# Two modulated transformer blocks with attention, pooling, convolution and Fourier mixing

A Trainium2 kernel in raw Bass, and a series of changes to it. Each change is traced through the code, then its result is given.

Weight tiles carry a running number `n` and alternate between two slots: the sync engine loads `WF`, the GpSimd engine splits it into `WH` and `WL`, and the tensor engine forms three products per tile in `acc`. For most tiles the scalar engine evacuates `acc` to `EV`, and the vector engine finishes the tile in SBUF. The semaphores `w_in`, `w_split`, `acc_done`, `acc_read` and `post_done` order these stages, while `Steps` lets an engine wait for its own earlier instructions by count. The rounds of the first attention also compute modulation columns in `bank7`, which `ada_out` reads and counts on `ada_read`. The four-trip Fourier loop passes data between the tensor, scalar and vector engines with `fold_ready`, `chan_done`, `vw_ready`, `seq_done`, `sb_ready`, `y_ready` and `brh_ready`.

## The inputs

The reference program's inputs, by name, type and shape:

~~~text
x: float32 [1, 1024, 1024]
c: float32 [1, 1024]
w_ada: float32 [1, 1024, 6144]
b_ada: float32 [1, 6144]
norm1_g: float32 [1, 1024]
w_in: float32 [1, 1024, 1280]
q_norm_g: float32 [1, 64]
k_norm_g: float32 [1, 64]
w_pool: float32 [1, 4, 128, 128]
pool_scale: float32 [1, 512]
w_out: float32 [1, 1024, 1024]
norm2_g: float32 [1, 1024]
w_up: float32 [1, 1024, 5632]
conv_w: float32 [1, 3, 5632]
conv_b: float32 [1, 5632]
w_down: float32 [1, 2816, 1024]
c_2: float32 [1, 1024]
ctx_2: float32 [1, 256, 1024]
c_ctx_2: float32 [1024]
norm_g_2: float32 [1, 1024]
w_ada_2: float32 [1, 1024, 3072]
b_ada_2: float32 [1, 3072]
w_in_2: float32 [1, 1024, 8192]
b_in_2: float32 [1, 8192]
w_conv_2: float32 [1, 3, 512]
b_conv_2: float32 [1, 512]
rpb_2: float32 [1, 8, 15, 31]
w_br_a_2: float32 [1, 512, 1024]
w_br_f_2: float32 [1, 512, 1024]
w_br_c_2: float32 [1, 512, 1024]
w_out_2: float32 [1, 1024, 1024]
final_g_2: float32 [1024]
~~~

## The kernel

This version passes the check below. Parts that the changes do not touch are left out, as marked.

~~~python
import math
from contextlib import ExitStack, contextmanager
import numpy as np
import concourse.bass as bass
from concourse import mybir
F32 = mybir.dt.float32
F32R = mybir.dt.float32r
ACT = mybir.ActivationFunctionType
ALU = mybir.AluOpType
AX = mybir.AxisListType
P = 128
D = 1024
T = 1024
KD = D // P
TT = T // P
HALF = 512
HD = 64
NQ, NKV = 8, 2
FF = 2816
FC = FF // P
GROUPS = (8, 8, 6)
POOL_W = (2, 4, 8, 16)
GRID = 64
ROWS = T // GRID
CTX = 256
KH, KW, QW = 8, 32, 16
NLOC = 12 * KW
NB = GRID // QW
EPS = 1e-6
NEG = -1e30
FEW = 16
KCS = [min(max(n * QW - 8, 0), GRID - KW) for n in range(NB)]
KIND = [0, 1, 1, 2]
SCALE = HD ** -0.5
NKEY = NLOC + CTX
NCH = 4 * NB + 2
NDFT = 2 * 4 * HALF + 2 * P + HALF
N_IN, N_OUT1 = 0, 14
MIXES = {8: 0, 10: 1, 12: 2, 13: 3}
POOLS = {6: 0, 7: 1, 9: 2, 11: 3}
N_UP, N_DOWN = [], []
# ... lines 42 to 47 left out
N_F = N_ATT2 + 16
N_GF = N_F + 8
N_GC = N_GF + 16
N_A = N_GC + 16
N_GA = N_A + 16
N_OUT2 = N_GA + 16
N_ALL = N_OUT2 + KD
_VECS = [("b_ada", 48), ("norm1_g", 8), ("pool_scale", 4), ("norm2_g", 8), ("conv_w", 132), ("conv_b", 44),
         ("b_ada_2", 24), ("norm_g_2", 8), ("b_in_2", 64), ("w_conv_2", 12), ("b_conv_2", 4), ("final_g_2", 8),
         ("c", 8), ("c_2", 16), ("q_norm_g", 1), ("k_norm_g", 1)]
VCOL, NVEC = {}, 0
# ... lines 59 to 61 left out
_CONSTS = [("ident", 128), ("headmean", 128), ("rot", 128), ("headsel", 2), ("one", 1), ("eps", 1), ("zero", 1), ("edge", 64)]
CCOL, NCONST = {}, 0
# ... lines 64 to 66 left out
class Steps:
    def __init__(self, eng, sem):
        self.eng, self.sem, self.done, self.before = eng, sem, 0, 0
    def did(self, ins):
        ins.then_inc(self.sem, 1)
        self.done += 1
    def settle(self):
        self.eng.wait_ge(self.sem, self.before + self.done)
    @contextmanager
    def loop(self, count, each):
        first = self.done
        with self.eng.Fori(0, count) as it:
            self.before = it * each
            yield it
        assert self.done - first == each, (self.done - first, each)
        self.before, self.done = 0, first + count * each
def build(nc, A, out):
    ctx = ExitStack()
    with ctx:
        BASE = 16512
        def at(name, kb, shape, dt=F32):
            return nc.alloc_sbuf_tensor_at(name, shape, dt, offset=BASE + int(kb * 1024))
        def sem(name):
            return ctx.enter_context(nc.semaphore(name))
        XT = at("XT", 0, [P, KD, T])
        QN = at("QN", 0, [P, 4, T])
        KN = at("KN", 16, [P, T])
        VN = at("VN", 20, [P, T])
        ROPE1 = at("ROPE1", 24, [P, T])
        ROPE2 = at("ROPE2", 28, [P, T])
        KHI = at("KHI", 24, [P, T], F32R)
        KLO = at("KLO", 28, [P, T])
        QST = [at(f"QST{s}", 24 + 4 * s, [P, NQ, P], F32R) for s in range(2)]
        HH = at("HH", 32, [P, KD, T], F32R)
        HL = at("HL", 64, [P, KD, T], F32R)
        SQ = [at(f"SQ{s}", 64 + 4 * s, [P, T]) for s in range(2)]
        PTH = at("PTH", 32, [P, TT, 4, P], F32R)
        PTL = at("PTL", 48, [P, TT, 4, P], F32R)
        EX = [at(f"EX{s}", 64 + 4 * s, [P, T]) for s in range(2)]
        VTOK = at("VTOK", 72, [P, TT, NKV, P], F32R)
        AR = [at(f"AR{s}", 80 + 4 * s, [P, KD, P]) for s in range(2)]
        QH = at("QH", 88, [P, 4, P], F32R)
        QL = at("QL", 90, [P, 4, P])
        OT = at("OT", 92, [P, 4, P])
        OTMP = at("OTMP", 94, [P, HALF])
        WADA = at("WADA", 96, [P, 4, KD, 4 * P])
        MH = at("MH", 96, [P, KD, T], F32R)
        ML = at("ML", 128, [P, KD, T], F32R)
        COS = at("COS", 96, [P, T])
        SIN = at("SIN", 100, [P, T])
        PLH = at("PLH", 104, [P, T], F32R)
        PLL = at("PLL", 108, [P, T], F32R)
        PAD = 8
        UP = at("UP", 128, [P, T + 2 * PAD])
        WINS = [at("WIN0", 132.5, [P, T + 2 * PAD]), at("WIN1", 137, [P, T + 2 * PAD])]
        GH = at("GH", 96, [P, 8, T], F32R)
        GL = at("GL", 128, [P, 8, T], F32R)
        CX = at("CX", 152, [P, KD, CTX])
        SQC = at("SQC", 120, [P, KD, CTX])
        HCH = at("HCH", 120, [P, KD, CTX], F32R)
        HCL = at("HCL", 152, [P, KD, CTX], F32R)
        BIAS = [at(f"BIAS{j}", 9 * j, [P, 6, NLOC]) for j in range(2)]
        VTOK2 = at("VTOK2", 18, [P, NCH, P])
        DG = [at(f"DG{s}", 27 + 0.5 * s, [P, P]) for s in range(2)]
# ... lines 131 to 134 left out
        SZ = at("SZ", 137, [P, T])
        VT2 = at("VT2", 141, [P, NB * ROWS * KW + CTX])
        CBF = at("CBF", 96, [P, 4, T])
        DFT = at("DFT", 0, [P, NDFT])
        VW = at("VW", 20, [P, 8, P])
        VROW = at("VROW", 24, [P, P])
        FE = at("FE", 25, [P, HALF + 1])
        FO = at("FO", 27.25, [P, HALF])
        SB = at("SB", 29.25, [P, HALF])
        ALT = at("ALT", 31.25, [P, 4])
        BRH = at("BRH", 128, [P, 4, T], F32R)
        BRL = at("BRL", 144, [P, 4, T], F32R)
        CBL = at("CBL", 96, [P, 4, T], F32R)
        CBH = at("CBH", 112, [P, 4, T], F32R)
        S = at("S", 0, [P, KD, T])
        SL = at("SL", 0, [P, KD, T], F32R)
        SH = at("SH", 96, [P, KD, T], F32R)
        XT2 = at("XT2", 32, [P, KD, T])
        WF = [at(f"WF{s}", 160 + 4 * s, [P, KD, P]) for s in range(2)]
        WH = [at(f"WH{s}", 168 + 4 * s, [P, KD, P], F32R) for s in range(2)]
        WL = [at(f"WL{s}", 176 + 4 * s, [P, KD, P], F32R) for s in range(2)]
        EV = [at(f"EV{s}", 184 + 4 * s, [P, T]) for s in range(2)]
        CV = [at(f"CV{s}", 192 + 4 * s, [P, T]) for s in range(2)]
        KSH = at("KSH", 184, [P, NKV, T], F32R)
        KSL = at("KSL", 192, [P, NKV, T], F32R)
        VEC = at("VEC", 200, [P, NVEC])
        CON = at("CON", 200 + 1.5625, [P, NCONST])
# ... lines 162 to 169 left out
        SD = at("SD", small + 0.59375, [P, TT])
        RS = at("RS", small + 0.625, [P, TT])
        QSD = at("QSD", small + 0.65625, [P, TT, NQ])
        RSP = at("RSP", small + 0.90625, [P, TT, NQ])
        RSN = at("RSN", small + 1.15625, [P, TT, NQ])
        MX = at("MX", small + 1.40625, [P, 8])
        NBI = at("NBI", small + 1.4375, [P, 8])
        SUM = at("SUM", small + 1.46875, [P, 8])
        RC = at("RC", small + 1.5, [P, 8])
        BQ8 = at("BQ8", small + 1.53125, [P, 8])
        def vec(name, j=0, w=1):
            c = VCOL[name] + j
            return VEC[:, c:c + w] if isinstance(j, int) else VEC[:, bass.ds(c, w)]
        def con(name, w, j=0):
            return CON[:, CCOL[name] + j:CCOL[name] + j + w]
        ident, one, eps, zero = con("ident", P), con("one", 1), con("eps", 1), con("zero", 1)
        acc = ctx.enter_context(nc.psum_tensor("acc", [P, 2, T], F32))
        turn = ctx.enter_context(nc.psum_tensor("turn", [P, T], F32))
        bank6 = ctx.enter_context(nc.psum_tensor("bank6", [P, HALF], F32))
        bank7 = ctx.enter_context(nc.psum_tensor("bank7", [P, HALF], F32))
# ... lines 190 to 232 left out
        def _(sp):
            def load_w(n, slot, name, index, k, first=False):
                if not first:
                    sp.wait_ge(w_split, n - 1)
                sp.dma_start(WF[slot][:, 0:k, :], A[name][index, :, :].rearrange("p (k n) -> p k n", n=P)
                             if isinstance(index, int) else
                             A[name][bass.ds(index, 1), :, :].rearrange("a p (k n) -> (a p) k n", n=P)
                             ).then_inc(w_in[slot], 16)
# ... lines 241 to 254 left out
            for n in range(2, N_OUT1 + 2):
                if n in MIXES:
                    load_w(n, n % 2, "w1", MIXES[n], 1)
                else:
                    load_w(n, n % 2, "w8", w8, KD)
                    w8 += 1
            sp.wait_ge(acc_done, N_OUT1)
            sp.wait_ge(hl_ready, KD)
            with sp.Fori(0, 4) as it:
# ... lines 264 to 272 left out
            with sp.Fori(0, 3) as it:
                for s in range(2):
                    load_w(it * 2 + (N_OUT1 + 2 + s), s, "w8", it * 2 + (w8 + s), KD)
            w8 += 6
            for g, gk in enumerate(GROUPS):
                with sp.Fori(0, gk) as it:
                    for s in range(2):
                        load_w(it * 2 + (N_UP[g] + s), s, "w8", it * 2 + (w8 + s), KD)
                w8 += 2 * gk
                if g == 2:
                    sp.wait_ge(acc_done, N_UP[2])
                    sp.dma_start(CX[:, :, :], A["ctxT"].rearrange("k p t -> p k t")).then_inc(cx_in, 16)
                name, first = ("w8", w8) if gk == KD else ("w6", 0)
                with sp.Fori(0, 4) as it:
                    for s in range(2):
                        load_w(it * 2 + (N_DOWN[g] + s), s, name, it * 2 + (first + s), gk)
                if gk == KD:
                    w8 += KD
            for s in range(2):
                load_w(N_ATT2 + s, s, "w8", w8 + s, KD)
            sp.wait_ge(post_done, N_ATT2)
            sp.dma_start(out.rearrange("k p t -> p k t"), XT[:, :, :]).then_inc(x_saved, 16)
            sp.wait_ge(x_saved, 16)
            sp.wait_ge(xn_ready, 3 * KD)
            for j in range(2):
                sp.dma_start(BIAS[j][:, :, :], A["bias"][j]).then_inc(bias_in[j], 16)
            for s in range(2):
                load_w(N_ATT2 + 2 + s, s, "w8", w8 + 2 + s, KD)
# ... lines 301 to 320 left out
            def gate_weights(n0, w8, w4):
                with sp.Fori(0, KD) as it:
                    load_w(it * 2 + n0, 0, "w8", it + w8, KD)
                    load_w(it * 2 + (n0 + 1), 1, "w4", it + w4, 4)
# ... lines 325 to 333 left out
            for s in range(2):
                load_w(N_OUT2 + s, s, "w8", w8 + s, KD)
            sp.wait_ge(acc_done, N_OUT2 - 1)
            sp.dma_start(XT2[:, :, :], out.rearrange("k p t -> p k t")).then_inc(x_back, 16)
            with sp.Fori(1, 4) as it:
# ... lines 339 to 345 left out
        def _(pool):
            steps = Steps(pool, pool_step)
            def split_w(n, slot, k, first=False):
                pool.wait_ge(w_in[slot], (n - slot) * 8 + 16)
                if not first:
                    pool.wait_ge(acc_done, n - 1)
                f, h = WF[slot][:, :, :].rearrange("p k n -> p (k n)"), WH[slot][:, :, :].rearrange("p k n -> p (k n)")
                pool.tensor_tensor(h[:, 0:FEW], f[:, 0:FEW], zero.to_broadcast([P, FEW]), ALU.add).then_inc(w_hi, 1)
                pool.tensor_scalar(h[:, FEW:k * P], f[:, FEW:k * P], 1.0, 1.0, ALU.mult, ALU.mult).then_inc(w_hi, 1)
                pool.wait_ge(w_hi, n * 2 + 2)
# ... lines 356 to 382 left out
        def _(pe):
            def gemm(n, slot, hi, lo, k_n=KD, ready=None, context=None):
                pe.wait_ge(w_split, n + 1)
                if not isinstance(n, int) or n >= 2:
                    pe.wait_ge(acc_read, n - 1)
                for k in range(k_n):
                    if ready is not None:
                        pe.wait_ge(ready, hl_base[0] + k + 1)
                    for w, x in ((WH, hi), (WH, lo), (WL, hi)):
                        for c in range(2):
                            last = pe.matmul(acc[:, slot, HALF * c:HALF * c + HALF], w[slot][:, k, :],
                                             x[:, k, HALF * c:HALF * c + HALF],
                                             start=(k == 0 and w is WH and x is hi), stop=(k == k_n - 1 and w is WL))
                if context is not None:
                    for k in range(k_n):
                        for w, x in ((WH, HCH), (WH, HCL), (WL, HCH)):
                            last = pe.matmul(context[:, 0:CTX], w[slot][:, k, :], x[:, k, :],
                                             start=(k == 0 and w is WH and x is HCH), stop=(k == k_n - 1 and w is WL))
                last.then_inc(acc_done, 1)
            hl_base = [0]
            def stats(q, k, first, last, nt=TT):
# ... lines 404 to 409 left out
            def slot_of(k):
                return k % 2 if isinstance(k, int) else slot_now[0]
# ... lines 412 to 453 left out
            for n in range(N_OUT1):
                if n in MIXES:
# ... lines 456 to 459 left out
                    for w, x in ((WH, PLH), (WH, PLL), (WL, PLH)):
                        for c in range(2):
                            mm = pe.matmul(acc[:, n % 2, HALF * c:HALF * c + HALF], w[n % 2][:, 0, :],
                                           x[:, HALF * c:HALF * c + HALF],
                                           start=(w is WH and x is PLH), stop=(w is WL))
                    mm.then_inc(acc_done, 1)
                else:
                    gemm(n, n % 2, HH, HL, ready=hl_ready if n == 0 else None)
# ... lines 468 to 472 left out
                mm = pe.transpose(turn[:, P * t:P * t + P], VN[:, P * t:P * t + P], ident)
            mm.then_inc(vt_done, 1)
            pe.wait_ge(kst_act, 4)
            pe.wait_ge(kst_dve, 4)
            pe.wait_ge(acc_read, N_OUT1)
            pe.wait_ge(vl_ready, 1)
            def ada_tile(it, j):
                s, h = j // 7, j % 7
                if j == 0:
                    pe.wait_ge(ada_read, it * 4 + 1)
                pe.wait_ge(ada_in[j % 2], it * 112 + 16 * (j // 2 + 1))
                for k in range(KD):
                    if h < 4:
                        mm = pe.matmul(bank7[:, 16 + 32 * s + h:17 + 32 * s + h], AR[j % 2][:, k, :], SC1[:, k:k + 1],
                                       start=(k == 0), stop=(k == KD - 1))
                    else:
                        c = 16 + 32 * s + 4 + 2 * (h - 4)
                        mm = pe.matmul(bank7[:, c:c + 2], AR[j % 2][:, k, :], SC2[:, k, :],
                                       start=(k == 0), stop=(k == KD - 1))
                mm.then_inc(ada_done, 1)
# ... lines 493 to 533 left out
            def residual_tiles(q, n0, hi, lo, k_n, with_stats):
                def pair(it, first):
                    for s in range(2):
                        gemm(it * 2 + (n0 + s), s, hi, lo, k_n)
                        if with_stats and not (first and s == 0):
                            slot_now[0] = 1 - s
                            stats(q, it * 2 + (s - 1), first and s == 1, False)
                pair(0, True)
                with pe.Fori(1, 4) as it:
                    pair(it, False)
                if with_stats:
                    stats(q, KD - 1, False, True)
            residual_tiles(1, N_OUT1, MH, ML, KD, True)
            spread_rs(1)
            for g, gk in enumerate(GROUPS):
# ... lines 549 to 551 left out
                with pe.Fori(1, gk) as it:
                    for s in range(2):
                        gemm(it * 2 + (N_UP[g] + s), s, HH, HL)
                pe.wait_ge(post_done, N_UP[g] + 2 * gk)
                if g == 2:
                    pe.wait_ge(csq_ready, 1)
# ... lines 558 to 639 left out
            pe.wait_ge(o2_ready, 64)
            pe.wait_ge(dft_in, 16)
            COS_T, SIN_T = DFT[:, 0:4 * HALF], DFT[:, 4 * HALF:8 * HALF]
            COS_C, SIN_C = DFT[:, 8 * HALF:8 * HALF + P], DFT[:, 8 * HALF + P:8 * HALF + 2 * P]
            SIGNS = DFT[0:1, 8 * HALF + 2 * P:NDFT]
            with pe.Fori(0, 4) as it:
                n = it * 2 + N_F
                gemm(n, 0, HH, HL)
                pe.wait_ge(fold_ready, it + 1)
                pe.wait_ge(y_ready, it * 2 + 1)
                for f, c, o in ((FE, COS_C, 0), (FO, SIN_C, HALF)):
                    for t in range(4):
                        pe.matmul(turn[:, o + P * t:o + P * t + P], f[:, P * t:P * t + P], c, start=True, stop=True)
                pe.matmul(bank6[0:1, 0:P], FE[:, HALF:HALF + 1], COS_C, start=True, stop=True)
                pe.matmul(bank6[:, P:P + 1], COS_C, ALT[:, 2:3], start=True, stop=True).then_inc(chan_done, 1)
                gemm(n + 1, 1, HH, HL)
                pe.wait_ge(vw_ready, it * 2 + 2)
                for t in range(4):
                    pe.matmul(bank7[:, :], VW[:, t, :], COS_T[:, HALF * t:HALF * t + HALF], start=(t == 0), stop=False)
                pe.matmul(bank7[:, :], VROW[0:1, :], SIGNS, start=False, stop=True)
                for t in range(4):
                    mm = pe.matmul(bank6[:, :], VW[:, 4 + t, :], SIN_T[:, HALF * t:HALF * t + HALF], start=(t == 0), stop=(t == 3))
                mm.then_inc(seq_done, 1)
            def gates(n0, hi, lo, sem_, value):
                with pe.Fori(0, KD) as it:
                    gemm(it * 2 + n0, 0, HH, HL)
                    pe.wait_ge(sem_, value)
                    gemm(it * 2 + (n0 + 1), 1, hi, lo, 4)
# ... lines 668 to 677 left out
        def _(act):
            steps = Steps(act, act_step)
            def evac_wait(n):
                act.wait_ge(acc_done, n + 1)
                if not isinstance(n, int) or n >= 2:
                    act.wait_ge(post_done, n - 1)
            def square(q, k, slot, src):
                if not isinstance(k, int) or q * KD + k >= 2:
                    act.wait_ge(sq_used, q * KD + k - 1)
                act.activation(SQ[slot][:, :], src, ACT.Square).then_inc(sq_ready, 1)
            def root(q, nt=TT):
                act.wait_ge(sq_used, q * KD + KD)
                act.activation(SD[:, 0:nt], bank6[:, 0:nt], ACT.Sqrt, bias=eps, scale=1.0 / D).then_inc(sd_ready, 1)
# ... lines 691 to 700 left out
            steps.did(act.activation(SC2[:, :, :], VEC[:, VCOL["c_2"]:VCOL["c_2"] + 16].rearrange("p (k a) -> p k a", a=2),
                                     ACT.Silu))
            act.activation(SC1[:, :], vec("c", 0, KD), ACT.Silu).then_inc(silu_ready, 1)
            act.wait_ge(x_in, 16)
            for k in range(KD):
# ... lines 706 to 709 left out
            def pool_first(g):
                act.wait_ge(pooled, g + 1)
                if g > 0:
                    act.wait_ge(acc_done, [8, 10, 12, 13][g - 1] + 1)
                act.activation(PLH[:, :], UP[:, PAD:PAD + T], ACT.Copy).then_inc(plh_ready, 1)
            for n in range(N_OUT1):
# ... lines 716 to 719 left out
                elif n in MIXES:
                    g = MIXES[n]
                    act.activation(EV[slot][:, :], src, ACT.Copy, scale=vec("pool_scale", g)).then_inc(acc_read, 1)
                    act.wait_ge(acc_read, n + 1)
                    act.activation(MH[:, 4 + g, :], EV[slot][:, :], ACT.Copy).then_inc(mixh_ready, 1)
# ... lines 725 to 751 left out
            vdst = VTOK[:, :, :, :].rearrange("p t v d -> p (t v) d")
            act.wait_ge(acc_done, N_OUT1)
            act.wait_ge(kst_act, 4)
            act.activation(vdst[:, :, 0:HD], vt, ACT.Copy).then_inc(vh_ready, 1)
# ... lines 756 to 766 left out
                def turned(u):
                    act.wait_ge(pt_done, it * 16 + (u + 1))
                    if u % 4 == 0 and u > 0:
                        act.wait_ge(pv_done, it * 4 + u // 4)
                    act.activation(PTH[:, :, u % 4, :], turn[:, :].rearrange("p (k q) -> p k q", q=P), ACT.Copy
                                   ).then_inc(pth_ready, 1)
                def gather_o(b):
                    act.wait_ge(pv_done, it * 4 + (b + 1))
                    if b > 0:
                        act.wait_ge(o_ready, it * 4 + b)
                    act.activation(OTMP[0:64, :], bank6[64:128, :], ACT.Copy).then_inc(otmp_ready, 1)
                    if b % 2 == 1:
                        act.wait_ge(o_ready, it * 4 + (b + 1))
                        act.activation(MH[:, 0:4, bass.ds(it * 256 + 128 * (b // 2), P)], OT[:, :, :], ACT.Copy
                                       ).then_inc(mh_ready, 1)
# ... lines 782 to 798 left out
            def residual_tiles(q, n0, gate, with_stats, stream=XT):
                with act.Fori(0, 4) as it:
                    for s in range(2):
                        n = it * 2 + (n0 + s)
                        evac_wait(n)
                        act.activation(EV[s][:, :], acc[:, s, :], ACT.Copy,
                                       scale=gate(it * 2 + s)).then_inc(acc_read, 1)
                        if with_stats:
                            act.wait_ge(post_done, n + 1)
                            square(q, it * 2 + s, s, stream[:, bass.ds(it * 2 + s, 1), :])
# ... lines 809 to 811 left out
            for g, gk in enumerate(GROUPS):
# ... lines 813 to 828 left out
                if g == 2:
                    act.wait_ge(cx_in, 16)
                    act.activation(SQC[:, :, :], CX[:, :, :], ACT.Square).then_inc(csq_ready, 1)
                    act.wait_ge(cstat_done, 1)
                    act.activation(SD[:, 0:2], bank6[:, 16:18], ACT.Sqrt, bias=eps, scale=1.0 / D).then_inc(csd_ready, 1)
# ... lines 834 to 840 left out
            act.wait_ge(ch_ready, KD)
            act.activation(HCH[:, :, :], CX[:, :, :], ACT.Copy).then_inc(hch_ready, 1)
            def b_in(j):
                return vec("b_in_2", j)
            with act.Fori(0, 4) as it:
                n, u0 = it * 4 + N_ATT2, it * 16
                act.wait_ge(acc_done, n + 1)
                steps.did(act.activation(K2[:, 0:T], acc[:, 0, :], ACT.Identity, bias=b_in(it + 28)))
                act.activation(K2[:, T:], bank7[:, 0:CTX], ACT.Identity, bias=b_in(it + 28)).then_inc(acc_read, 1)
                act.wait_ge(acc_done, n + 2)
                v = acc[:, 1, :].rearrange("p (r c) -> p r c", c=GRID)
                for b in range(NB):
                    dst = VT2[:, HALF * b:HALF * b + HALF].rearrange("p (r c) -> p r c", c=KW)
                    act.activation(dst, v[:, :, KCS[b]:KCS[b] + KW], ACT.Identity, bias=b_in(it + 32))
                act.activation(VT2[:, NB * HALF:], bank6[:, 0:CTX], ACT.Identity, bias=b_in(it + 32)).then_inc(acc_read, 1)
                act.wait_ge(acc_done, n + 3)
                for half in range(2):
                    src = acc[:, 0, HALF * half:HALF * half + HALF].rearrange("p (r n c) -> p n r c", n=NB, c=QW)
# ... lines 859 to 861 left out
                def values_by_key(b, c0, c1):
                    act.wait_ge(vt2_done, it * 3 + (b + 1))
                    act.activation(VTOK2[:, c0:c1, :], turn[:, 0:P * (c1 - c0)].rearrange("p (c d) -> p c d", d=P), ACT.Copy
                                   ).then_inc(vtok2_ready, 1)
                act.wait_ge(x_saved, 16)
                values_by_key(0, 0, 8)
                act.wait_ge(acc_done, n + 4)
                act.activation(SZ[:, :], acc[:, 1, :], ACT.Silu, bias=b_in(it + 36)).then_inc(acc_read, 1)
                values_by_key(1, 8, 16)
                values_by_key(2, 16, 18)
                def turned(u):
                    act.wait_ge(pt2_done, u0 + (u + 1))
                    if u >= 2:
                        act.wait_ge(pv2_done, u0 + (u - 1))
                    act.activation(PT2[u % 2][:, :], turn[:, 0:NKEY], ACT.Copy).then_inc(pt2_ready, 1)
# ... lines 877 to 884 left out
                turned(15)
                act.wait_ge(pv2_done, u0 + 16)
            act.wait_ge(o2_ready, 64)
            act.activation(CBH[:, :, :], CBF[:, :, :], ACT.Copy).then_inc(cbh_ready, 1)
            with act.Fori(0, 4) as it:
                n = it * 2 + N_F
                evac_wait(n)
                act.activation(EV[0][:, :], acc[:, 0, :], ACT.Identity, bias=b_in(it + 16)).then_inc(acc_read, 1)
                act.wait_ge(chan_done, it + 1)
                act.activation(VW[:, :, :], turn[:, :].rearrange("p (c d) -> p c d", d=P), ACT.Copy).then_inc(vw_ready, 1)
                act.activation(VROW[0:1, :], bank6[0:1, 0:P], ACT.Copy)
                act.activation(ALT[:, 3:4], bank6[:, P:P + 1], ACT.Copy).then_inc(vw_ready, 1)
                evac_wait(n + 1)
                act.activation(EV[1][:, :], acc[:, 1, :], ACT.Silu, bias=b_in(it + 20)).then_inc(acc_read, 1)
                act.wait_ge(seq_done, it + 1)
                act.activation(SB[:, :], bank6[:, :], ACT.Copy).then_inc(sb_ready, 1)
                act.wait_ge(y_ready, it * 2 + 3)
                act.activation(BRH[:, bass.ds(it, 1), :], CV[1][:, :], ACT.Copy).then_inc(brh_ready, 1)
            def gates(n0, b0, last=False):
                with act.Fori(0, KD) as it:
                    n = it * 2 + n0
                    evac_wait(n)
                    act.activation(EV[0][:, :], acc[:, 0, :], ACT.Sigmoid, bias=b_in(it + b0)).then_inc(acc_read, 1)
                    evac_wait(n + 1)
                    act.activation(EV[1][:, :], acc[:, 1, :], ACT.Copy).then_inc(acc_read, 1)
                    if last:
                        act.wait_ge(sums_ready, it + 1)
                        act.activation(SH[:, bass.ds(it, 1), :], S[:, bass.ds(it, 1), :], ACT.Copy).then_inc(sh_ready, 1)
            gates(N_GF, 56 - 8)
            gates(N_GC, 56)
            with act.Fori(0, 4) as it:
                n = it * 4 + N_A
                for j, (s, b0, fn) in enumerate(((0, 0, ACT.Identity), (1, 8, ACT.Identity), (0, 4, ACT.Identity),
                                                 (1, 12, ACT.Silu))):
                    evac_wait(n + j)
                    act.activation(EV[s][:, :], acc[:, s, :], fn, bias=b_in(it + b0)).then_inc(acc_read, 1)
                act.wait_ge(y_ready, it + 10)
                act.activation(BRH[:, bass.ds(it, 1), :], CV[0][:, :], ACT.Copy).then_inc(brh_ready, 1)
            gates(N_GA, 40, last=True)
            residual_tiles(3, N_OUT2, lambda k: MOD2[:, bass.ds(k + 16, 1), 0], True, XT2)
            root(3)
        @block.vector
        def _(dve):
            steps = Steps(dve, dve_step)
            def link(ins):
                steps.did(ins)
                steps.settle()
            def invert(q, nt=TT):
                dve.wait_ge(sd_ready, q + 1)
                dve.reciprocal(RS[:, 0:nt], SD[:, 0:nt]).then_inc(rs_ready, 1)
            def normed(q, src, hh, hl, w=T):
                dve.wait_ge(rb_done, q + 1)
                def second(k):
                    dve.wait_ge(hh_ready, q * KD + k + 1)
                    dve.tensor_tensor(hl[:, k, :], CV[k % 2][:, 0:w], hh[:, k, :].bitcast(F32), ALU.subtract
                                      ).then_inc(hl_ready, 1)
                for k in range(KD):
                    if k >= 2:
                        dve.wait_ge(hf_ready, q * KD + k - 1)
                    dve.tensor_tensor(EV[k % 2][:, 0:w], src(k), turn[:, 0:w], ALU.mult).then_inc(xn_ready, 1)
                    if k > 0:
                        second(k - 1)
                second(KD - 1)
            invert(0)
            dve.wait_ge(mod1_done, 4)
            dve.tensor_tensor(MOD1[:, 0:16], bank7[:, 0:16], vec("b_ada", 0, 16), ALU.add).then_inc(ada_read, 1)
            dve.wait_ge(ada_read, 1)
            dve.scalar_tensor_tensor(out=A1[:, :], in0=MOD1[:, 8:16], scalar=1.0, in1=vec("norm1_g", 0, KD), op0=ALU.add,
                                     op1=ALU.mult).then_inc(mods_ready, 1)
            normed(0, lambda k: XT[:, k, :], HH, HL)
            dve.wait_ge(rope_in, 32)
            for b in (UP, *WINS):
                steps.did(dve.memset(b[:, 0:PAD], 0.0))
                steps.did(dve.memset(b[:, PAD + T:], 0.0))
            steps.settle()
            def rope(n, m):
# ... lines 961 to 965 left out
                if m == 0:
                    dve.wait_ge(ksd_ready, 1)
                    link(dve.reciprocal(CV[1][:, :], CV[1][:, :]))
                dve.wait_ge(acc_read, n + 1)
                steps.did(dve.tensor_tensor(ROPE1[:, :], e[:, :], COS[:, :], ALU.mult))
                dve.wait_ge(rot_done, m + 1)
                link(dve.tensor_tensor(ROPE2[:, :], turn[:, :], SIN[:, :], ALU.mult))
                if m == 0:
                    link(dve.tensor_tensor(ROPE1[:, :], ROPE1[:, :], ROPE2[:, :], ALU.add))
                    dve.tensor_tensor(dst, ROPE1[:, :], CV[1][:, :], ALU.mult).then_inc(post_done, 1)
                else:
                    dve.tensor_tensor(dst, ROPE1[:, :], ROPE2[:, :], ALU.add).then_inc(post_done, 1)
            def windows(n, g):
                dve.wait_ge(acc_read, n + 1)
# ... lines 980 to 1002 left out
            def mix_second(n, g):
                dve.wait_ge(mixh_ready, g + 1)
                dve.tensor_tensor(ML[:, 4 + g, :], EV[n % 2][:, :], MH[:, 4 + g, :].bitcast(F32), ALU.subtract
                                  ).then_inc(post_done, 1)
# ... lines 1007 to 1033 left out
            with steps.loop(4, 22) as it:
# ... lines 1035 to 1042 left out
                def turned(u):
                    dve.wait_ge(pth_ready, it * 16 + (u + 1))
                    dve.tensor_tensor(PTL[:, :, u % 4, :], turn[:, :].rearrange("p (k q) -> p k q", q=P),
                                      PTH[:, :, u % 4, :].bitcast(F32), ALU.subtract).then_inc(ptl_ready, 1)
                def gather_o(b):
                    dve.wait_ge(otmp_ready, it * 4 + (b + 1))
                    if b % 2 == 0 and b > 0:
                        dve.wait_ge(ml_ready, it * 2 + b // 2)
                    g = b % 2
                    o = bank6[0:64, :].rearrange("p (i j q) -> p i j q", j=2, q=P)
                    m = OTMP[0:64, :].rearrange("p (i j q) -> p i j q", j=2, q=P)
                    link(dve.tensor_tensor(OT[0:64, 2 * g:2 * g + 2, :], o[:, :, 0, :], m[:, :, 0, :], ALU.add))
                    dve.tensor_tensor(OT[64:128, 2 * g:2 * g + 2, :], o[:, :, 1, :], m[:, :, 1, :], ALU.add).then_inc(o_ready, 1)
                    if g == 1:
                        dve.wait_ge(mh_ready, it * 2 + (b // 2 + 1))
                        sl = bass.ds(it * 256 + 128 * (b // 2), P)
                        dve.tensor_tensor(ML[:, 0:4, sl], OT[:, :, :], MH[:, 0:4, sl].bitcast(F32), ALU.subtract
                                          ).then_inc(ml_ready, 1)
                def ada_out(s):
# ... lines 1062 to 1064 left out
                    dve.tensor_tensor(MOD1[:, bass.ds(b1, 4)], bank7[:, c:c + 4], vec("b_ada", b1, 4), ALU.add
                                      ).then_inc(ada_read, 1)
                    dve.tensor_tensor(MOD2[:, bass.ds(b2, 3), :], bank7[:, c + 4:c + 10].rearrange("p (a b) -> p a b", b=2),
                                      vec("b_ada_2", b2, 3).unsqueeze(2).to_broadcast([P, 3, 2]), ALU.add).then_inc(ada_read, 1)
                for u in range(16):
                    j = u % 2
                    dve.wait_ge(scores_done, it * 16 + (u + 1))
                    link(dve.tensor_reduce(MX[:, j:j + 1], acc[:, j, :], AX.X, ALU.max))
                    dve.tensor_tensor(NBI[:, j:j + 1], MX[:, j:j + 1],
                                      RSN[:, :, :].rearrange("p t h -> p (t h)")[:, bass.ds(it * 16 + u, 1)], ALU.mult
# ... lines 1075 to 1079 left out
                    if u == 15:
                        ada_out(0)
                        ada_out(1)
                    dve.wait_ge(exp_done, it * 16 + (u + 1))
                    if u >= 2:
                        dve.wait_ge(p_ready, it * 16 + (u - 1))
                    dve.reciprocal(RC[:, j:j + 1], SUM[:, j:j + 1]).then_inc(rc_ready, 1)
                turned(15)
                gather_o(3)
                dve.wait_ge(ada_read, it * 4 + 5)
                dve.wait_ge(ml_ready, it * 2 + 2)
            link(dve.scalar_tensor_tensor(out=A2[:, :], in0=MOD1[:, 32:40], scalar=1.0, in1=vec("norm2_g", 0, KD), op0=ALU.add,
                                          op1=ALU.mult))
            for v in range(2):
                link(dve.scalar_tensor_tensor(out=A3[:, :, v], in0=MOD2[:, 8:16, v], scalar=1.0, in1=vec("norm_g_2", 0, KD),
                                              op0=ALU.add, op1=ALU.mult))
            def residual_tiles(n0, arrivals=None, stream=XT):
                def pair(it):
                    for s in range(2):
                        if arrivals:
                            dve.wait_ge(arrivals[2 * it + s], 16)
                        dve.wait_ge(acc_read, it * 2 + (n0 + s + 1))
                        x = stream[:, 2 * it + s, :] if isinstance(it, int) else stream[:, bass.ds(it * 2 + s, 1), :]
                        dve.tensor_tensor(x, x, EV[s][:, :], ALU.add).then_inc(post_done, 1)
                if arrivals:
                    for it in range(4):
                        pair(it)
                else:
                    with dve.Fori(0, 4) as it:
                        pair(it)
# ... lines 1110 to 1112 left out
            def shifted(s, f):
                link(dve.scalar_tensor_tensor(out=CV[s][:, 1:T], in0=EV[s][:, 0:T - 1], scalar=vec("conv_w", f), in1=CV[s][:, 1:T],
                                              op0=ALU.mult, op1=ALU.add))
                return dve.scalar_tensor_tensor(out=CV[s][:, 0:T - 1], in0=EV[s][:, 1:T], scalar=vec("conv_w", f + 88),
                                                in1=CV[s][:, 0:T - 1], op0=ALU.mult, op1=ALU.add)
# ... lines 1118 to 1143 left out
            dve.wait_ge(hch_ready, 1)
            dve.tensor_tensor(HCL[:, :, :], CX[:, :, :], HCH[:, :, :].bitcast(F32), ALU.subtract).then_inc(hcl_ready, 1)
            with steps.loop(4, 32) as it:
                n, u0 = it * 4 + N_ATT2, it * 16
# ... lines 1148 to 1155 left out
                def diagonal(u):
                    dve.wait_ge(exp2_done, u0 + (u + 1))
                    dve.reciprocal(RC[:, u % 2:u % 2 + 1], SUM[:, u % 2:u % 2 + 1]).then_inc(rc_ready, 1)
                    dve.wait_ge(rc_ready, u0 + (64 + u + 1))
                    dve.tensor_scalar(DG[u % 2][:, :], ident, RC[:, u % 2:u % 2 + 1], None, ALU.mult).then_inc(dg_ready, 1)
                def gather(u):
# ... lines 1162 to 1166 left out
                    def grid(x):
                        return x[rows, HALF * half:HALF * half + HALF].rearrange("p (r c) -> p r c", c=GRID)[:, :, QW * c:QW * c + QW]
                    branch = CBF[rows, bass.ds(it, 1), :].rearrange("p a t -> p (a t)")
                    dve.tensor_tensor(branch[:, HALF * half:HALF * half + HALF].rearrange("p (r c) -> p r c", c=GRID)
                                      [:, :, QW * c:QW * c + QW],
                                      (bank6, bank7)[u % 2][rows, 0:P].rearrange("p (r c) -> p r c", c=QW), grid(SZ), ALU.mult
                                      ).then_inc(o2_ready, 1)
                for u in range(16):
# ... lines 1175 to 1177 left out
                    diagonal(u)
                gather(14)
                gather(15)
                dve.wait_ge(o2_ready, u0 + 16)
                dve.tensor_copy(MX[:, 6:7], eps).then_inc(post_done, 4)
                dve.wait_ge(post_done, n + 4)
            dve.wait_ge(cbh_ready, 1)
            dve.tensor_tensor(CBL[:, :, :], CBF[:, :, :], CBH[:, :, :].bitcast(F32), ALU.subtract).then_inc(cbl_ready, 1)
            dve.wait_ge(dft_in, 16)
            dve.tensor_copy(FO[:, 0:1], zero).then_inc(y_ready, 1)
            with steps.loop(4, 5) as it:
                n = it * 2 + N_F
                u = EV[0]
                dve.wait_ge(acc_read, n + 1)
                steps.did(dve.tensor_tensor(FE[:, 1:HALF], u[:, 1:HALF], u[:, T - 1:HALF:-1], ALU.add))
                steps.did(dve.tensor_tensor(FO[:, 1:HALF], u[:, 1:HALF], u[:, T - 1:HALF:-1], ALU.subtract))
                steps.did(dve.tensor_copy(FE[:, 0:HALF + 1:HALF], u[:, 0:HALF + 1:HALF]))
                pairs = u[:, :].rearrange("p (t a) -> p a t", a=2)
                link(dve.tensor_reduce(ALT[:, 0:2], pairs, AX.X, ALU.add))
                dve.tensor_tensor(ALT[:, 2:3], ALT[:, 0:1], ALT[:, 1:2], ALU.subtract).then_inc(fold_ready, 1)
                dve.tensor_copy(MX[:, 6:7], eps).then_inc(post_done, 1)
                dve.wait_ge(sb_ready, it + 1)
                y = CV[0]
                dve.tensor_tensor(y[:, 0:HALF], bank7[:, :], SB[:, :], ALU.subtract)
                dve.tensor_tensor(y[:, HALF + 1:T], bank7[:, HALF - 1:0:-1], SB[:, HALF - 1:0:-1], ALU.add).then_inc(y_ready, 1)
                steps.did(dve.tensor_copy(y[:, HALF:HALF + 1], ALT[:, 3:4]))
                dve.wait_ge(y_ready, it * 2 + 2)
                steps.settle()
                dve.wait_ge(acc_read, n + 2)
                dve.tensor_tensor(CV[1][:, :], y[:, :], EV[1][:, :], ALU.mult).then_inc(y_ready, 1)
                dve.wait_ge(brh_ready, it + 1)
                dve.tensor_tensor(BRL[:, bass.ds(it, 1), :], CV[1][:, :], BRH[:, bass.ds(it, 1), :].bitcast(F32), ALU.subtract
                                  ).then_inc(post_done, 1)
                dve.wait_ge(post_done, n + 2)
            with dve.Fori(0, KD) as it:
                dve.wait_ge(acc_read, it * 2 + (N_GF + 2))
                dve.tensor_tensor(S[:, bass.ds(it, 1), :], EV[0][:, :], EV[1][:, :], ALU.mult).then_inc(post_done, 2)
            def gates(n0, last=False):
                with steps.loop(KD, 1) as it:
                    s = S[:, bass.ds(it, 1), :]
                    dve.wait_ge(acc_read, it * 2 + (n0 + 2))
                    link(dve.tensor_tensor(CV[0][:, :], EV[0][:, :], EV[1][:, :], ALU.mult))
                    if last:
                        dve.tensor_tensor(s, s, CV[0][:, :], ALU.add).then_inc(sums_ready, 1)
                        dve.wait_ge(sh_ready, it + 1)
                        dve.tensor_tensor(SL[:, bass.ds(it, 1), :], s, SH[:, bass.ds(it, 1), :].bitcast(F32), ALU.subtract
                                          ).then_inc(post_done, 2)
                    else:
                        dve.tensor_tensor(s, s, CV[0][:, :], ALU.add).then_inc(post_done, 2)
                    dve.wait_ge(post_done, it * 2 + (n0 + 2))
            dve.wait_ge(post_done, N_GC)
            gates(N_GC)
            with steps.loop(4, 5) as it:
# ... lines 1231 to 1234 left out
                def tap(i):
                    return vec("w_conv_2", it + 4 * i)
# ... lines 1237 to 1244 left out
                dve.wait_ge(acc_read, n + 4)
                dve.tensor_tensor(CV[0][:, :], CV[0][:, :], EV[1][:, :], ALU.mult).then_inc(y_ready, 1)
                dve.wait_ge(brh_ready, it + 5)
                steps.did(dve.tensor_tensor(BRL[:, bass.ds(it, 1), :], CV[0][:, :], BRH[:, bass.ds(it, 1), :].bitcast(F32),
# ... lines 1249 to 1260 left out
def tiles_of(w):
    i, o = w.shape
    return np.ascontiguousarray(w.reshape(i // P, P, o // P, P).transpose(2, 1, 0, 3)).reshape(o // P, P, -1)
def cols_of(v):
    return np.asarray(v).reshape(-1, P).T
def layout(x):
# ... lines 1267 to 1293 left out
    def in_turn(names, count):
        return w2[[col[name] + i for i in range(count) for name in names]]
# ... lines 1296 to 1319 left out
    pos = np.stack([np.repeat(np.arange(ROWS), GRID), np.tile(np.arange(GRID), ROWS)]).astype(np.float32)
# ... lines 1321 to 1341 left out
    dft = np.concatenate([rows(np.cos(ang_t)), rows(np.sin(ang_t)), np.cos(ang_c) * norm, np.sin(ang_c) * norm,
                          np.tile(1.0 - 2.0 * (t % 2), (P, 1))], axis=1).astype(np.float32)
# ... lines 1344 to 1351 left out
def kernel(**inputs):
# ... lines 1353 to 1356 left out
    aps = {name: nc.dram_tensor(f"in_{name}", a.shape, mybir.dt.from_np(a.dtype), kind="ExternalInput").ap()
           for name, a in arrays.items()}
    out = nc.dram_tensor("out_xT", (KD, P, T), F32, kind="ExternalOutput").ap()
# ... lines 1360 to 1363 left out
~~~

## The check

Each version is built for the chip and then run in the instruction-level simulator with its race detector on. The run must end, and the outputs must be finite and agree with the reference within bounds. A version can fail by a data race (a PSUM bank conflict among them), a semaphore race, a deadlock, NaN or inf, wrong values, a read of memory that it has not written, or a refusal by the build. The simulator fills memory that was never written with NaN and refuses most reads of bytes that still belong to an earlier tile.

## Change 1, to the kernel above

~~~diff
--- before.py
+++ after.py
@@ -891,6 +891,7 @@
                 evac_wait(n)
                 act.activation(EV[0][:, :], acc[:, 0, :], ACT.Identity, bias=b_in(it + 16)).then_inc(acc_read, 1)
                 act.wait_ge(chan_done, it + 1)
+                act.wait_ge(seq_done, it)
                 act.activation(VW[:, :, :], turn[:, :].rearrange("p (c d) -> p c d", d=P), ACT.Copy).then_inc(vw_ready, 1)
                 act.activation(VROW[0:1, :], bank6[0:1, 0:P], ACT.Copy)
                 act.activation(ALT[:, 3:4], bank6[:, P:P + 1], ACT.Copy).then_inc(vw_ready, 1)
@@ -1086,7 +1087,7 @@
                     dve.reciprocal(RC[:, j:j + 1], SUM[:, j:j + 1]).then_inc(rc_ready, 1)
                 turned(15)
                 gather_o(3)
-                dve.wait_ge(ada_read, it * 4 + 5)
+                dve.wait_ge(ada_read, it * 4 + 4)
                 dve.wait_ge(ml_ready, it * 2 + 2)
             link(dve.scalar_tensor_tensor(out=A2[:, :], in0=MOD1[:, 32:40], scalar=1.0, in1=vec("norm2_g", 0, KD), op0=ALU.add,
                                           op1=ALU.mult))
@@ -1184,7 +1185,7 @@
             dve.wait_ge(cbh_ready, 1)
             dve.tensor_tensor(CBL[:, :, :], CBF[:, :, :], CBH[:, :, :].bitcast(F32), ALU.subtract).then_inc(cbl_ready, 1)
             dve.wait_ge(dft_in, 16)
-            dve.tensor_copy(FO[:, 0:1], zero).then_inc(y_ready, 1)
+            steps.did(dve.tensor_copy(FO[:, 0:1], zero))
             with steps.loop(4, 5) as it:
                 n = it * 2 + N_F
                 u = EV[0]
~~~

The change adds a `seq_done` wait before the `VW` copy, lowers the vector engine's `ada_read` wait by one, and moves the `FO[:, 0:1]` copy's increment from `y_ready` to `dve_step`. Two things are to be checked: whether the last `MOD2` write is complete before `A3` is computed, and whether every `y_ready` wait can be reached by increments that do not depend on it.

`ada_read` gets 1 from the first `MOD1` add and 4 per round, so round `it` ends at `it * 4 + 5`, and its last increment is `ada_out(1)`'s `MOD2` add. Behind that add stand the `RC` reciprocal, `turned(15)`, `gather_o(3)` and the linked `A2` instruction, all on the vector engine. The wait that `link` makes on the later `A2` instruction covers that add, so `A3` reads finished data. The added `act.wait_ge(seq_done, it)` asks for 0 in trip 0.

`y_ready` now enters the Fourier loop at 0, and `pe.wait_ge(y_ready, it * 2 + 1)` asks for 1. The first increment is the second `y` add, behind `sb_ready` at 1. The scalar engine raises `sb_ready` only past `act.wait_ge(chan_done, it + 1)`, and `chan_done` comes from a `bank6` matmul behind the tensor engine's stopped wait. The three engines wait on each other. The vector engine's own wait for `it * 2 + 2` has only one increment ahead of it, a second fault that is never reached.

Verdict: it deadlocks.

Result: the version deadlocked.

~~~text
DeadlockException: Deadlock detected!
simulate(): machine quiescent with 45 timeline(s) still parked — deadlock:
  core 0 I-1332: parked on SemWait { wait: SyncWait { sync_type: semaphore, id: 111, ant_name: Some("acc_done"), wait_mode: sem_ge_reg, wait_value: None, wait_reg: Some("Pool_tmp_1312") }, receive_overhead_ns: 35 }
  core 0 I-1333: parked on DeviceAcquire { device: Engine { engine: Pool, component: WAIT_STAGE }, role: OTHER, parts: DeviceParts { mask: 65535, mode: 0 } }
  core 0 I-5659: parked on DeviceAcquire { device: Engine { engine: PE, component: WAIT_STAGE }, role: OTHER, parts: DeviceParts { mask: 65535, mode: 0 } }
  core 0 I-5659: parked on SemWait { wait: SyncWait { sync_type: semaphore, id: 209, ant_name: Some("y_ready"), wait_mode: sem_ge_reg, wait_value: None, wait_reg: Some("PE_tmp_5656") }, receive_overhead_ns: 29 }
[cut]
~~~

## Change 2, to the kernel above

~~~diff
--- before.py
+++ after.py
@@ -479,7 +479,7 @@
             def ada_tile(it, j):
                 s, h = j // 7, j % 7
                 if j == 0:
-                    pe.wait_ge(ada_read, it * 4 + 1)
+                    pe.wait_ge(ada_read, it * 4)
                 pe.wait_ge(ada_in[j % 2], it * 112 + 16 * (j // 2 + 1))
                 for k in range(KD):
                     if h < 4:
@@ -646,7 +646,8 @@
                 n = it * 2 + N_F
                 gemm(n, 0, HH, HL)
                 pe.wait_ge(fold_ready, it + 1)
-                pe.wait_ge(y_ready, it * 2 + 1)
+                pe.wait_ge(y_ready, it * 2)
+                pe.wait_ge(vw_ready, it * 2)
                 for f, c, o in ((FE, COS_C, 0), (FO, SIN_C, HALF)):
                     for t in range(4):
                         pe.matmul(turn[:, o + P * t:o + P * t + P], f[:, P * t:P * t + P], c, start=True, stop=True)
@@ -891,6 +892,7 @@
                 evac_wait(n)
                 act.activation(EV[0][:, :], acc[:, 0, :], ACT.Identity, bias=b_in(it + 16)).then_inc(acc_read, 1)
                 act.wait_ge(chan_done, it + 1)
+                act.wait_ge(seq_done, it)
                 act.activation(VW[:, :, :], turn[:, :].rearrange("p (c d) -> p c d", d=P), ACT.Copy).then_inc(vw_ready, 1)
                 act.activation(VROW[0:1, :], bank6[0:1, 0:P], ACT.Copy)
                 act.activation(ALT[:, 3:4], bank6[:, P:P + 1], ACT.Copy).then_inc(vw_ready, 1)
@@ -898,7 +900,7 @@
                 act.activation(EV[1][:, :], acc[:, 1, :], ACT.Silu, bias=b_in(it + 20)).then_inc(acc_read, 1)
                 act.wait_ge(seq_done, it + 1)
                 act.activation(SB[:, :], bank6[:, :], ACT.Copy).then_inc(sb_ready, 1)
-                act.wait_ge(y_ready, it * 2 + 3)
+                act.wait_ge(y_ready, it * 2 + 2)
                 act.activation(BRH[:, bass.ds(it, 1), :], CV[1][:, :], ACT.Copy).then_inc(brh_ready, 1)
             def gates(n0, b0, last=False):
                 with act.Fori(0, KD) as it:
@@ -918,7 +920,7 @@
                                                  (1, 12, ACT.Silu))):
                     evac_wait(n + j)
                     act.activation(EV[s][:, :], acc[:, s, :], fn, bias=b_in(it + b0)).then_inc(acc_read, 1)
-                act.wait_ge(y_ready, it + 10)
+                act.wait_ge(y_ready, it + 9)
                 act.activation(BRH[:, bass.ds(it, 1), :], CV[0][:, :], ACT.Copy).then_inc(brh_ready, 1)
             gates(N_GA, 40, last=True)
             residual_tiles(3, N_OUT2, lambda k: MOD2[:, bass.ds(k + 16, 1), 0], True, XT2)
@@ -947,8 +949,7 @@
                 second(KD - 1)
             invert(0)
             dve.wait_ge(mod1_done, 4)
-            dve.tensor_tensor(MOD1[:, 0:16], bank7[:, 0:16], vec("b_ada", 0, 16), ALU.add).then_inc(ada_read, 1)
-            dve.wait_ge(ada_read, 1)
+            link(dve.tensor_tensor(MOD1[:, 0:16], bank7[:, 0:16], vec("b_ada", 0, 16), ALU.add))
             dve.scalar_tensor_tensor(out=A1[:, :], in0=MOD1[:, 8:16], scalar=1.0, in1=vec("norm1_g", 0, KD), op0=ALU.add,
                                      op1=ALU.mult).then_inc(mods_ready, 1)
             normed(0, lambda k: XT[:, k, :], HH, HL)
@@ -1086,7 +1087,7 @@
                     dve.reciprocal(RC[:, j:j + 1], SUM[:, j:j + 1]).then_inc(rc_ready, 1)
                 turned(15)
                 gather_o(3)
-                dve.wait_ge(ada_read, it * 4 + 5)
+                dve.wait_ge(ada_read, it * 4 + 4)
                 dve.wait_ge(ml_ready, it * 2 + 2)
             link(dve.scalar_tensor_tensor(out=A2[:, :], in0=MOD1[:, 32:40], scalar=1.0, in1=vec("norm2_g", 0, KD), op0=ALU.add,
                                           op1=ALU.mult))
@@ -1184,11 +1185,12 @@
             dve.wait_ge(cbh_ready, 1)
             dve.tensor_tensor(CBL[:, :, :], CBF[:, :, :], CBH[:, :, :].bitcast(F32), ALU.subtract).then_inc(cbl_ready, 1)
             dve.wait_ge(dft_in, 16)
-            dve.tensor_copy(FO[:, 0:1], zero).then_inc(y_ready, 1)
+            steps.did(dve.tensor_copy(FO[:, 0:1], zero))
             with steps.loop(4, 5) as it:
                 n = it * 2 + N_F
                 u = EV[0]
                 dve.wait_ge(acc_read, n + 1)
+                dve.wait_ge(chan_done, it)
                 steps.did(dve.tensor_tensor(FE[:, 1:HALF], u[:, 1:HALF], u[:, T - 1:HALF:-1], ALU.add))
                 steps.did(dve.tensor_tensor(FO[:, 1:HALF], u[:, 1:HALF], u[:, T - 1:HALF:-1], ALU.subtract))
                 steps.did(dve.tensor_copy(FE[:, 0:HALF + 1:HALF], u[:, 0:HALF + 1:HALF]))
@@ -1201,7 +1203,7 @@
                 dve.tensor_tensor(y[:, 0:HALF], bank7[:, :], SB[:, :], ALU.subtract)
                 dve.tensor_tensor(y[:, HALF + 1:T], bank7[:, HALF - 1:0:-1], SB[:, HALF - 1:0:-1], ALU.add).then_inc(y_ready, 1)
                 steps.did(dve.tensor_copy(y[:, HALF:HALF + 1], ALT[:, 3:4]))
-                dve.wait_ge(y_ready, it * 2 + 2)
+                dve.wait_ge(y_ready, it * 2 + 1)
                 steps.settle()
                 dve.wait_ge(acc_read, n + 2)
                 dve.tensor_tensor(CV[1][:, :], y[:, :], EV[1][:, :], ALU.mult).then_inc(y_ready, 1)
~~~

The first `MOD1` add and the `FO[:, 0:1]` copy now count on `dve_step`, the printed `ada_read` and `y_ready` waits drop by one, and waits on `vw_ready`, `seq_done` and `chan_done` are added. Two things are to be checked: whether each lowered `y_ready` wait still covers the write it guards, and whether `ada_tile` writes `bank7` only after the first `MOD1` add has read it.

`y_ready` now rises only twice per Fourier trip, so trip `it` starts at `2 * it`. The second `y` add makes it `it * 2 + 1`, the vector engine's wait, and the product into `CV[1]` makes it `it * 2 + 2`, the scalar engine's wait before `BRH`. The tensor engine's `it * 2` needs every increment of earlier trips. The loop ends at 8, so `it + 9` is the product into `CV[0]` of the later loop. The `FO[:, 0:1]` copy is in the `dve_step` count that `link` settles before `fold_ready`. The added waits for `vw_ready` at `it * 2`, `seq_done` at `it` and `chan_done` at `it` name events of earlier trips, and all are 0 in trip 0.

The first `MOD1` add reads `bank7[:, 0:16]` and is settled by `link` before `A1` and `normed(0, ...)` are issued. `normed` raises `hl_ready`, which the tensor engine's gemm 0 awaits up to 8, ahead of any `ada_tile`. In later rounds `ada_read` at `it * 4` is the full count of four adds per round, so all four reads of `bank7` in each earlier round are over.

Verdict: it passes the check.

Result: the version passed the check.

## Change 3, to the kernel above

~~~diff
--- before.py
+++ after.py
@@ -1086,7 +1086,7 @@
                     dve.reciprocal(RC[:, j:j + 1], SUM[:, j:j + 1]).then_inc(rc_ready, 1)
                 turned(15)
                 gather_o(3)
-                dve.wait_ge(ada_read, it * 4 + 5)
+                dve.wait_ge(ada_read, it * 4 + 4)
                 dve.wait_ge(ml_ready, it * 2 + 2)
             link(dve.scalar_tensor_tensor(out=A2[:, :], in0=MOD1[:, 32:40], scalar=1.0, in1=vec("norm2_g", 0, KD), op0=ALU.add,
                                           op1=ALU.mult))
~~~

The vector engine's `ada_read` wait at the end of each attention round drops from `it * 4 + 5` to `it * 4 + 4`. Two things are to be checked: whether the last `MOD2` add of `ada_out(1)` is complete before `A3` reads `MOD2`, and whether `ada_tile` overwrites `bank7` in the next round only after both `ada_out` calls have read it.

`ada_read` rises once at the first `MOD1` add and four times per round, so round `it` issues increments up to `it * 4 + 5`. The lowered wait leaves out one, the `MOD2` add of `ada_out(1)`. That add is followed on the vector engine by the `RC` reciprocal, `turned(15)` and `gather_o(3)`. The last `ML` subtract of `gather_o(3)` is what `dve.wait_ge(ml_ready, it * 2 + 2)` awaits, at two increments per round. After round 3, the `A2` instruction is linked as well before `A3` is issued. By the Trainium skill's page "VectorE: DVE Perf Modes", one intervening op already removes a stale same-engine read; here there are several, with waits on later ones. `A3` therefore reads a finished `MOD2`.

In `ada_tile`, `j == 0` still waits for `ada_read` at `it * 4 + 1`. That value is 1 plus all four adds of each of the `it` earlier rounds, the last `MOD2` add included. The matmuls of round `it` into `bank7` start only after every one of those adds, which read it, has been counted.

Verdict: it passes the check.

Result: the version passed the check.

## Change 4, on top of change 2

~~~diff
--- before.py
+++ after.py
@@ -1185,7 +1185,7 @@
             dve.wait_ge(cbh_ready, 1)
             dve.tensor_tensor(CBL[:, :, :], CBF[:, :, :], CBH[:, :, :].bitcast(F32), ALU.subtract).then_inc(cbl_ready, 1)
             dve.wait_ge(dft_in, 16)
-            steps.did(dve.tensor_copy(FO[:, 0:1], zero))
+            dve.tensor_copy(FO[:, 0:1], zero).then_inc(y_ready, 1)
             with steps.loop(4, 5) as it:
                 n = it * 2 + N_F
                 u = EV[0]
~~~

The copy that zeroes `FO[:, 0:1]` increments `y_ready` again, in place of its `dve_step` count, while all `y_ready` waits keep their values. Two things are to be checked: whether the scalar engine's wait for `it * 2 + 2` holds the `BRH` copy until `CV[1]` is written, and whether the vector engine's product into `CV[1]` starts only after all of `y` is written.

The copy makes `y_ready` 1 before the loop. In trip 0 the second `y` add makes it 2, and the product into `CV[1]` would make it 3. The scalar engine's `act.wait_ge(y_ready, it * 2 + 2)` asks for 2, so the `y` add releases the `BRH` copy, which reads `CV[1]`. The product is held by `acc_read` at `n + 2`, raised by the `EV[1]` activation, which stands ahead of the `BRH` copy in the scalar queue. No wait orders the product's write against that read, so the two race and `BRH` can take old contents of `CV[1]`.

`dve.wait_ge(y_ready, it * 2 + 1)` is already met when a trip begins. `steps.settle()` still waits for the `y[:, HALF:HALF + 1]` copy, queued behind both `y` adds. That wait on the later copy covers both `y` adds as well, so `y` is whole. The later `act.wait_ge(y_ready, it + 9)` is likewise one increment early for `CV[0]`, but trip 0 of the Fourier loop comes first.

Verdict: it fails with a data race.

Result: the version failed with a data race.

~~~text
RaceCondition: Single-core race (core 0)
WRITE(CV1_128) without proper synchronization with prior op READ(CV1_128) which is Activation instruction #664, but this WRITE is only synchronized with Activation instructions through #663.
Prior Instruction I-7530 : ACT Activation out=[dt.float32r@BRH_111_set:R[Activation_tmp_7528][[4096, 128], [1, 1024]]] in=[dt.float32@CV1_128_set:[[1024, 128], [1, 1024]], 0, 1, 0] func=ActivationFunctionType.Copy  update:S[brh_ready]++1
Current Instruction I-9253 : DVE TensorTensor wait:S[acc_read]>=R[DVE_tmp_9250] out=[dt.float32@CV1_128_set:[[1024, 128], [1, 1024]]] in=[dt.float32@CV0_127_set:[[1024, 128], [1, 1024]], dt.float32@EV1_126_set:[[1024, 128], [1, 1024]]] op=AluOpType.mult  update:S[y_ready]++1
~~~
